# A change to a kernel

A Trainium2 kernel in raw Bass for eight cores. Each change is traced through the code before it is run; then its result is given, and at the end why.

## The inputs

From the reference program:

~~~python
D_MODEL = 1024
BATCH = 1
SEQ = 16384
DEPTH = 1
HEAD_DIM = 64
ATTN_GROUPS = ((128, 1), (512, 4), (2048, 16))
HEADS_PER_GROUP = 4
N_ATTN_HEADS = HEADS_PER_GROUP * len(ATTN_GROUPS)
ATTN_WIDTH = N_ATTN_HEADS * HEAD_DIM
ATTN_OUT_WIDTH = HEADS_PER_GROUP * HEAD_DIM
POOL_WINDOWS = (2, 4, 8, 16)
POOL_GROUP_WIDTH = D_MODEL // 16
POOL_WIDTH = POOL_GROUP_WIDTH * len(POOL_WINDOWS)
N_BRANCHES = 2
IN_WIDTH = 3 * ATTN_WIDTH + POOL_WIDTH + N_BRANCHES * D_MODEL
FFN_HIDDEN = -(-8 * D_MODEL // (3 * 256)) * 256
ROPE_THETA = 10000.0
EPS = 1e-6
NEG_INF = -1e30
kernel_name = "hybrid_dilated_attn_pool_gated_swiglu"
def setup_inputs(seed: int = 0) -> dict:
    key = jax.random.key(seed)
    ks = jax.random.split(key, 13)
    f32 = jnp.float32
    def w(k, shape, fan_in):
        return jax.random.normal(k, shape, f32) * (fan_in ** -0.5)
    def gain(k, n):
        return 1.0 + 0.1 * jax.random.normal(k, (DEPTH, n), f32)
    return {
        "x": jax.random.normal(ks[0], (BATCH, SEQ, D_MODEL), f32),
        "g_pre_mix": gain(ks[1], D_MODEL),
        "w_in": w(ks[2], (DEPTH, D_MODEL, IN_WIDTH), D_MODEL),
        "w_pool_mix": w(ks[3], (DEPTH, len(POOL_WINDOWS), POOL_GROUP_WIDTH, POOL_GROUP_WIDTH), POOL_GROUP_WIDTH),
        "pool_scale": gain(ks[4], POOL_WIDTH),
        "w_proj_attn": w(ks[5], (DEPTH, ATTN_OUT_WIDTH, D_MODEL), ATTN_OUT_WIDTH),
        "w_proj_pool": w(ks[6], (DEPTH, POOL_WIDTH, D_MODEL), POOL_WIDTH),
        "w_out": w(ks[7], (DEPTH, D_MODEL, D_MODEL), D_MODEL),
        "g_post_mix": gain(ks[8], D_MODEL),
        "g_pre_ffn": gain(ks[9], D_MODEL),
        "w_gate_up": w(ks[10], (DEPTH, D_MODEL, 2 * FFN_HIDDEN), D_MODEL),
        "w_down": w(ks[11], (DEPTH, FFN_HIDDEN, D_MODEL), FFN_HIDDEN),
        "g_post_ffn": gain(ks[12], D_MODEL),
    }
~~~

## The kernel

This version passes the check below. Parts that the changes do not touch are left out, as marked.

~~~python
import numpy as np
import concourse.bass as bass
import concourse.mybir as mybir
from concourse.bass_utils import run_bass_kernel_spmd
F32 = mybir.dt.float32
BF16 = mybir.dt.bfloat16
AF = mybir.ActivationFunctionType
ALU = mybir.AluOpType
NCORES = 8
S = 16384
D = 1024
T = S // NCORES
NT = T // 128
HT = 2048
FF = 2816
NJ = FF // 128
EPS = 1e-6
KB = 1024
DEBUG_TAPS = False
class Ev:
    __slots__ = ("sem", "val")
    def __init__(self, sem, val):
        self.sem = sem
        self.val = val
class Eng:
    def __init__(self, name):
        self.name = name
        self.ops = []
        self.meta = []
        self.sem = None
        self.count = 0
        self.seen = {}
    def wait(self, *evs):
        for ev in evs:
            if ev is None:
                continue
            if isinstance(ev, (list, tuple)):
                self.wait(*ev)
                continue
            key = id(ev.sem)
            if self.seen.get(key, 0) >= ev.val:
                continue
            self.seen[key] = ev.val
            sem, val = ev.sem, ev.val
            self.meta.append(("wait", id(sem), val))
            self.ops.append(lambda e, sem=sem, val=val: e.wait_ge(sem, val))
    def op(self, fn, waits=(), signal=True):
        self.wait(*waits)
        if signal:
            self.count += 1
            sem, val = self.sem, self.count
            self.meta.append(("inc", id(sem), 1))
            self.ops.append(lambda e, fn=fn, sem=sem: fn(e).then_inc(sem, 1))
            return Ev(sem, val)
        self.ops.append(lambda e, fn=fn: fn(e))
        return None
    def last(self):
        return Ev(self.sem, self.count) if self.count else None
    def dma(self, out, in_, dsem, waits=(), **kw):
        self.wait(*waits)
        dsem.count += 16
        sem = dsem.sem
        self.meta.append(("inc", id(sem), 16))
        self.ops.append(lambda e, out=out, in_=in_, sem=sem, kw=kw: e.dma_start(out=out, in_=in_, **kw).then_inc(sem, 16))
        return Ev(sem, dsem.count)
class DSem:
    def __init__(self, sem):
        self.sem = sem
        self.count = 0
class Prog:
# ... lines 71 to 83 left out
    def new_sem(self, name):
        cm = self.nc.semaphore(name)
        h = cm.__enter__()
        self._ctx.append(cm)
        return h
    def dsem(self, name):
        return DSem(self.new_sem(name))
    def sb(self, name, shape, dtype, off):
        esz = 2 if dtype == BF16 else 4
        n = 1
        for s_ in shape[1:]:
            n *= s_
        assert off % 32 == 0, (name, off)
        assert off + n * esz <= ARENA_BYTES, (name, off, n * esz)
        self.nsb += 1
        return self.nc.alloc_sbuf_tensor_at("%s_%d" % (name, self.nsb), list(shape), dtype, offset=ARENA_BASE + off)
    def barrier(self):
        evs = [e.last() for e in self.cengs]
        for e in self.engs:
            e.wait(*evs)
# ... lines 104 to 130 left out
            def _(e):
                for f in self.pe.ops:
                    f(e)
            @block.scalar
            def _(e):
                for f in self.act.ops:
                    f(e)
            @block.vector
            def _(e):
                for f in self.dve.ops:
                    f(e)
            @block.gpsimd
            def _(e):
                for f in self.pool.ops:
                    f(e)
            @block.sync
            def _(e):
                for f in self.sp.ops:
                    f(e)
        for cm in reversed(self._ctx):
            cm.__exit__(None, None, None)
ARENA_BASE = 18432
ARENA_BYTES = 229376 - ARENA_BASE
class Ring:
    def __init__(self, items):
        self.items = list(items)
        self.free = [None] * len(self.items)
        self.i = 0
    def get(self):
        k = self.i % len(self.items)
        self.i += 1
        return k, self.items[k], self.free[k]
    def release(self, k, ev):
        self.free[k] = ev
def build_program(taps=(), stop_after=None):
    nc = bass.Bass("TRN2", target_bir_lowering=False)
    def din(name, shape, dt=F32):
        return nc.dram_tensor(name, list(shape), dt, kind="ExternalInput").ap()
# ... lines 169 to 173 left out
    wu_d = din("wu", [2, 128, 8, 128])
    wg_d = din("wg", [8, 128, 2, 8, 128])
    wmix_d = din("wmix", [4, 64, 64])
    wpa_d = din("wpa", [128, 2, D])
    wpp_d = din("wpp", [128, 2, D])
    wout_d = din("wout", [128, 8, D])
    wgu_d = din("wgu", [NJ, 128, 2, 8, 128])
    wdn_d = din("wdn", [128, NJ, D])
    cpk_d = din("cpk", [128, 52])
    gpost_d = din("gpost", [128, D])
    gfin_d = din("gfin", [128, D])
    cos_d = din("cost", [128, HT + T])
    sin_d = din("sint", [128, HT + T])
    ident_d = din("ident", [128, 128])
    rotm_d = din("rotm", [128, 128])
    masks_d = din("masks", [128, 3, 512])
    out_d = nc.dram_tensor("out", [T, D], F32, kind="ExternalOutput").ap()
    x1s_d = nc.dram_tensor("x1s", [T, D], F32, kind="Internal").ap()
    tap_d = {}
    for name, shape, dt in taps:
        tap_d[name] = nc.dram_tensor("tap_" + name, list(shape), dt, kind="ExternalOutput").ap()
    P = Prog(nc)
    pe, act, dve, pool, sp = P.pe, P.act, P.dve, P.pool, P.sp
    d_tap = P.dsem("d_tap")
    def tap(name, ap):
        if name not in tap_d:
            return
        P.barrier()
        nd = len(tap_d[name].shape)
        idx = tuple(slice(None) for _ in range(nd))
        evt = sp.dma(tap_d[name][idx], ap, d_tap)
        for e_ in P.engs:
            e_.wait(evt)
    def finish():
        P.barrier()
        P.run()
        pscm.__exit__(None, None, None)
        return nc
    pscm = nc.psum_tensor("ps", [128, 8, 512], F32)
    ps = pscm.__enter__()
    bank_free = [None] * 8
    o = 0
    def take(nbytes):
        nonlocal o
        r = o
        o += (nbytes + 63) // 64 * 64
        return r
    ident = P.sb("ident", [128, 128], BF16, take(256))
    rotm = P.sb("rotm", [128, 128], BF16, take(256))
# ... lines 223 to 235 left out
    R_HT = take(32 * KB)
    R_K = take(35328)
    R_Q = take(24 * KB)
    R_V = take(36480)
    R_W = take(24 * KB)
    R_WS = take(8 * KB)
    R_ST = take(17 * KB)
    R_ZT = take(8 * KB)
    R_YP = take(8 * KB)
    R_PT = take(4 * KB)
    R_END = o
    assert o + 4 * KB <= ARENA_BYTES, o
    hT = P.sb("hT", [128, 8, 2048], BF16, R_HT)
    kT = [P.sb("kT0", [128, 2, 2176], BF16, R_K),
          P.sb("kT1", [128, 2, 2560], BF16, R_K + 8704),
          P.sb("kT2", [128, 2, 4096], BF16, R_K + 8704 + 10240)]
    KOFF = [1920, 1536, 0]
    qT = P.sb("qT", [128, 6, 2048], BF16, R_Q)
    R_X = R_V + 8 * KB
    v_part = [(0, 16, P.sb("vA0", [128, 16, 4, 64], BF16, R_V)), (16, 48, P.sb("vA1", [128, 32, 4, 64], BF16, R_X)),
              (48, 69, P.sb("vA2", [128, 21, 4, 64], BF16, R_X + 16512))]
    def v_blk(blk):
        for lo, hi, t in v_part:
            if lo <= blk < hi:
                return t[:, blk - lo, :, :]
    d_c = P.dsem("d_const")
    ev_const = act.dma(cpk[:, :], cpk_d[:, :], d_c)
    act.wait(ev_const)
    ev_ms1 = dve.op(lambda e: e.memset(nhalf[:, :], -0.5))
    ev_ms3 = dve.op(lambda e: e.memset(onesb[:, :], 1.0))
    ev_ms4 = dve.op(lambda e: e.memset(wmixb[:, :, :], 0.0))
    pool.wait(ev_ms1)
    dve.wait(ev_const)
    wqk = P.sb("wqk", [128, 12, 8, 128], BF16, R_W)
    wvr = P.sb("wvr", [128, 3, 8, 256], BF16, R_YP)
    wu_t = [P.sb("wu%d" % i, [128, 8, 128], BF16, R_WS + i * 2 * KB) for i in range(2)]
    wld_ev = {}
    wld_sem = {}
    def wload(group, out, in_, waits=()):
        if group not in wld_sem:
            wld_sem[group] = P.dsem("d_w_" + group)
        wld_ev[group] = pool.dma(out, in_, wld_sem[group], waits=list(waits))
    def load_wk(g):
        for c in (6 + 2 * g, 7 + 2 * g):
            wload("wk%d" % g, wqk[:, c, :, :], wk_d[c - 6])
    def load_wv(g):
        wload("wv%d" % g, wvr[:, 2 - g, :, :], wv_d[g])
    def load_wq(g):
        for c in (2 * g, 2 * g + 1):
            wload("wq%d" % g, wqk[:, c, :, :], wq_d[c])
    wload("ident", ident[:, :], ident_d[:, :])
    pe.wait(wld_ev["ident"])
    ss_col = [0]
    rstd_mode = {"act": False}
    def rstd_chain(ev_ss, col):
        if rstd_mode["act"]:
            e1 = act.op(lambda e: e.activation(out=msA[:, col:col + 1], in_=ssA[:, col:col + 1], func=AF.Sqrt, scale=1.0 / D, bias=EPS), waits=[ev_ss])
            return dve.op(lambda e: e.reciprocal(out=rsA[:, col:col + 1], in_=msA[:, col:col + 1]), waits=[e1])
        e1 = pool.op(lambda e: e.tensor_scalar(out=msA[:, col:col + 1], in0=ssA[:, col:col + 1], scalar1=1.0 / D, scalar2=EPS,
                                               op0=ALU.mult, op1=ALU.add), waits=[ev_ss])
        e2 = pool.op(lambda e: e.tensor_tensor(out=rsA[:, col:col + 1], in0=msA[:, col:col + 1], in1=nhalf[:, :], op=ALU.pow), waits=[e1])
        return e2
    NXB = 10
# ... lines 299 to 304 left out
    def sq_accum(in_ap, col, waits, jl=None, st=None):
        jl = junks if jl is None else jl
        st = junk_st if st is None else st
        k = st["i"] % 2
        st["i"] += 1
        ev = act.op(lambda e: e.activation(out=jl[k][:, :], in_=in_ap, func=AF.Square, accum_out=ssA[:, col:col + 1]),
                    waits=list(waits) + [st["ev"][k]])
        st["ev"][k] = ev
        return ev
    d_x = [P.dsem("d_x%d" % i) for i in range(NXB + 4)]
    xst_free = [None] * (NXB + 4)
    xsb_free = [None, None, None]
    tr_ring = Ring([0, 1])
    hTh = P.sb("hTh", [128, 8, 2048], BF16, R_Q)
    NTH = HT // 128
    hTf = P.sb("hTf", [128, 8, 1024], F32, R_HT)
    xld, xcol, xss, xrs, xsc, hev = {}, {}, {}, {}, {}, {}
    def x_buf(i):
        n = i - NTH
        if n < 0:
            return i % NXB, xst[i % NXB][:, :].rearrange("p (a b) -> p a b", a=2)
        if 4 <= n < 8:
            return NXB + n - 4, hTf[:, 2 * (n - 4):2 * (n - 4) + 2, 512:1024]
        return n % 4, xst[n % 4][:, :].rearrange("p (a b) -> p a b", a=2)
    def x_load(i):
        xb, buf = x_buf(i)
        src = xh[i * 128:(i + 1) * 128, :] if i < NTH else xo[(i - NTH) * 128:(i - NTH + 1) * 128, :]
        xld[i] = sp.dma(buf, src.rearrange("p (a b) -> p a b", a=2), d_x[xb], waits=[xst_free[xb]])
    def t_sq(i):
        col = xcol[i] = ss_col[0] % 48
        ss_col[0] += 1
        jk = junk_st["i"] % 2
        junk_st["i"] += 1
        ev = act.op(lambda e: e.activation(out=junks[jk][:, :].rearrange("p (a b) -> p a b", a=2), in_=x_buf(i)[1], func=AF.Square,
                                           accum_out=ssA[:, col:col + 1]), waits=[xld[i], junk_st["ev"][jk]])
        junk_st["ev"][jk] = ev
        if i < NTH:
            xrs[i] = rstd_chain(ev, col)
        else:
            xss[i] = act.op(lambda e: e.activation(out=msA[:, col:col + 1], in_=ssA[:, col:col + 1], func=AF.Sqrt, scale=1.0 / D, bias=EPS), waits=[ev])
    def t_rc(i):
        col = xcol[i]
        xrs[i] = dve.op(lambda e: e.reciprocal(out=rsA[:, col:col + 1], in_=msA[:, col:col + 1]), waits=[xss[i]])
    def t_xs(i, on_act):
        xb, buf = x_buf(i)
        b3, col = i % 3, xcol[i]
        dst = xsb[b3][:, :].rearrange("p (a b) -> p a b", a=2)
        if on_act:
            ev = act.op(lambda e: e.activation(out=dst, in_=buf, func=AF.Copy, scale=rsA[:, col:col + 1]), waits=[xrs[i], xsb_free[b3]])
        else:
            ev = dve.op(lambda e: e.tensor_scalar(out=dst, in0=buf, scalar1=rsA[:, col:col + 1], scalar2=None, op0=ALU.mult),
                        waits=[xrs[i], xsb_free[b3]])
        xst_free[xb] = ev
        xsc[i] = ev
    def t_tr(i):
        b3 = i % 3
        k_, bank, fr = tr_ring.get()
        psb = ps[:, bank, :].bitcast(BF16).rearrange("p (k t) -> p k t", k=8)
        pe.wait(xsc[i], fr)
        for k in range(8):
            ev_tr = pe.op(lambda e, k=k: e.transpose(out=psb[:, k, :], in_=xsb[b3][:, k * 128:(k + 1) * 128], identity=ident[:, :]),
                          signal=(k == 7))
        xsb_free[b3] = ev_tr
        dst, c0 = (hTh, i * 128) if i < NTH else (hT, (i - NTH) * 128)
        ew = [xsc[t] for t in (range(6, NTH) if i < NTH + 8 else range(NTH + 4, NTH + 8))] if i >= NTH else []
        ev_ev = dve.op(lambda e: e.tensor_tensor(out=dst[:, :, c0:c0 + 128], in0=psb,
                                                 in1=gpre[:, :].unsqueeze(2).to_broadcast([128, 8, 128]), op=ALU.mult), waits=[ev_tr] + ew)
        tr_ring.release(k_, ev_ev)
        bank_free[bank] = ev_ev
        hev[i] = ev_ev
    pj_ring = Ring([2, 3, 4, 5, 6, 7])
    def proj_fm(wfn, rhsfn, n, extra_waits=()):
        k_, bank, fr = pj_ring.get()
        pe.wait(fr, bank_free[bank], *extra_waits)
        ev = None
        for k in range(8):
            ev = pe.op(lambda e, k=k: e.matmul(ps[:, bank, 0:n], lhsT=wfn(k), rhs=rhsfn(k), start=(k == 0), stop=(k == 7)),
                       signal=(k == 7))
        return k_, bank, ev
    RS = R_V + 8 * KB
# ... lines 385 to 391 left out
    cs_left = [0, 0]
    def load_tables(b, col0, nuse):
        assert cs_left[b] == 0
        cs_left[b] = nuse
        sp.dma(cs[b][0][:, :], cos_d[:, col0:col0 + 512], d_cs[b], waits=[cs_free[b]])
        return b, sp.dma(cs[b][1][:, :], sin_d[:, col0:col0 + 512], d_cs[b])
    DIL = (1, 4, 16)
    def q_dst(c, b):
        g = c // 2
        if g == 0:
            return qT[:, c, b * 512:(b + 1) * 512]
        n = 512 // DIL[g]
        return qT[:, c, :].rearrange("p (r L) -> p r L", r=DIL[g])[:, :, b * n:(b + 1) * n]
    def k_dst(g, pr, e0, n):
        if g == 0:
            return kT[0][:, pr, e0 - KOFF[0]:e0 - KOFF[0] + n]
        j0 = (e0 - KOFF[g]) // DIL[g]
        return kT[g][:, pr, :].rearrange("p (r L) -> p r L", r=DIL[g])[:, :, j0:j0 + n // DIL[g]]
    rope_state = {"pending": None, "u": 0, "qb_free": [None, None], "t1_free": [None, None], "t2_free": [None, None]}
    def rope_flush():
        pd = rope_state["pending"]
        rope_state["pending"] = None
        if pd is None:
            return
        (ub, n, g, bankA, kA, evA, ev_qb, csb, t0, ev_cs, dst) = pd
        kB, bankB, frB = pj_ring.get()
        ev_rot = pe.op(lambda e: e.matmul(ps[:, bankB, 0:n], lhsT=rotm[:, :], rhs=qb_t[ub][:, 0:n], start=True, stop=True),
                       waits=[ev_qb, frB, bank_free[bankB], wld_ev["rotm"]])
        rope_state["qb_free"][ub] = ev_rot
        ev_t1 = dve.op(lambda e: e.tensor_tensor(out=t1_t[ub][:, 0:n], in0=ps[:, bankA, 0:n], in1=cs[csb][0][:, t0:t0 + n], op=ALU.mult),
                       waits=[evA, ev_qb, ev_cs, rope_state["t1_free"][ub]])
        ev_t2 = dve.op(lambda e: e.tensor_tensor(out=t2_t[ub][:, 0:n], in0=ps[:, bankB, 0:n], in1=cs[csb][1][:, t0:t0 + n], op=ALU.mult),
                       waits=[ev_rot, rope_state["t2_free"][ub]])
        pj_ring.release(kA, ev_t1)
        bank_free[bankA] = ev_t1
        pj_ring.release(kB, ev_t2)
        bank_free[bankB] = ev_t2
        cs_free[csb] = ev_t2
        cs_left[csb] -= 1
        i0, i1 = t1_t[ub][:, 0:n], t2_t[ub][:, 0:n]
        if g:
            i0, i1 = (t.rearrange("p (j r) -> p r j", r=DIL[g]) for t in (i0, i1))
        ev_o = pool.op(lambda e: e.tensor_tensor(out=dst, in0=i0, in1=i1, op=ALU.add), waits=[ev_t1, ev_t2])
        rope_state["t1_free"][ub] = ev_o
        rope_state["t2_free"][ub] = ev_o
        rope_state["out"] = ev_o
    def rope_unit(chunk, src, n, g, tab, dst, waits, t0=0):
        u = rope_state["u"]
        rope_state["u"] += 1
        ub = u % 2
        k_, bank, ev = proj_fm(lambda k: wqk[:, chunk, k, :], lambda k: src[:, k, :], n, waits)
        ev_qb = act.op(lambda e: e.activation(out=qb_t[ub][:, 0:n], in_=ps[:, bank, 0:n], func=AF.Copy),
                       waits=[ev, rope_state["qb_free"][ub]])
        rope_flush()
        rope_state["pending"] = (ub, n, g, bank, k_, ev, ev_qb, tab[0], t0, tab[1], dst)
    def v_block(wv_tile, g, tok_ap_fn, blk, extra_waits=(), evac="act"):
        k_, bank, fr = pj_ring.get()
        pe.wait(fr, bank_free[bank], *extra_waits)
        ev = None
        for k in range(8):
            ev = pe.op(lambda e, k=k: e.matmul(ps[:, bank, 0:256], lhsT=tok_ap_fn(k), rhs=wv_tile[:, 2 - g, k, :], start=(k == 0), stop=(k == 7)),
                       signal=(k == 7))
        src = ps[:, bank, 0:256].rearrange("p (h d) -> p h d", h=4)
        if evac == "act":
            ev2 = act.op(lambda e: e.activation(out=v_blk(blk), in_=src, func=AF.Copy), waits=[ev])
        else:
            ev2 = dve.op(lambda e: e.tensor_copy(out=v_blk(blk), in_=src), waits=[ev])
        pj_ring.release(k_, ev2)
        bank_free[bank] = ev2
        return ev2
    def blk_idx(g, s_, m):
        if g == 0:
            return 48 if m == 0 else 31 + m
        if g == 1:
            return 49 + s_ if m == 0 else 16 + 4 * s_ + (m - 1)
        return 53 + s_ if m == 0 else s_
    def k_halo(tab, g, e0, n, t0=0):
        return [lambda pr=pr: rope_unit(6 + 2 * g + pr, hTh[:, :, e0:e0 + n], n, g, tab, k_dst(g, pr, e0, n),
                                        [wld_ev["wk%d" % g], [hev[t] for t in range(e0 // 128, (e0 + n) // 128)]], t0) for pr in range(2)]
    def v_halo(g, r, evac):
        v_block(wvr, g, lambda k: hTh[:, k, KOFF[g] + r:2048:DIL[g]], blk_idx(g, r, 0), extra_waits=[wld_ev["wv%d" % g]], evac=evac)
    for i in range(4):
        x_load(i)
    tab_h = [load_tables(0, 0, 2)]
    for i in range(4, NXB):
        x_load(i)
    tab_h.append(load_tables(1, 512, 2))
    wplan = {0: [lambda: load_wk(2)], 1: [lambda: wload("rotm", rotm[:, :], rotm_d[:, :])], 4: [lambda: load_wv(2)],
             8: [lambda: load_wk(1)], 10: [lambda: load_wk(0)], 12: [lambda: load_wv(1)], 14: [lambda: load_wv(0)],
             16: [lambda: load_wq(0)], 17: [lambda: load_wq(2)], 18: [lambda: load_wq(1)]}
    k2 = []
    for s_ in range(NTH + 3):
        if s_ < NTH:
            t_sq(s_)
        for f in wplan.get(s_, ()):
            f()
        if 0 <= s_ - 3:
            t_tr(s_ - 3)
            if s_ >= 7 and s_ % 4 == 3:
                k2 = k_halo(tab_h[s_ // 4 - 1], 2, 512 * (s_ // 4 - 1), 512)
            if k2:
                k2.pop(0)()
            elif s_ >= 9 and s_ % 4 == 1:
                rope_flush()
                if s_ == 9:
                    tab_h.append(load_tables(0, 1024, 2))
                if s_ == 13:
                    tab_h.append(load_tables(1, 1536, 6))
        i = s_ - 2
        if 0 <= i < NTH:
            t_xs(i, i % 3 == 0)
            if i + NXB < NTH:
                x_load(i + NXB)
            if 10 <= i < 14:
                x_load(NTH + i - 10)
    xst_free[NXB:] = [[xsc[t] for t in range(6, NTH)]] * 4
    for n in range(4, 8):
        x_load(NTH + n)
    k2 = k_halo(tab_h[3], 2, 1536, 512)
    k1 = k_halo(tab_h[3], 1, 1536, 512)
    k0 = k_halo(tab_h[3], 0, 1920, 128, 384)
    own = NTH
    own_k = [0]
    def own_tick():
        k = own_k[0]
        own_k[0] += 1
        if 0 <= k - 1 < NT:
            t_rc(own + k - 1)
        if 0 <= k - 3 < NT:
            t_tr(own + k - 3)
        if 0 <= k - 2 < NT:
            n = k - 2
            t_xs(own + n, True)
            if n < 4:
                x_load(own + n + 8)
            elif 8 <= n < 12:
                x_load(own + n + 4)
        if k < NT:
            t_sq(own + k)
    k2[0]()
    own_tick()
    k2[1]()
    for r in range(16):
        v_halo(2, r, "dve")
        if r == 1:
            rope_flush()
            tab_own = load_tables(0, HT, 12)
        if r % 3 == 2:
            own_tick()
        if r == 5:
            for c in range(2):
                wload("wu", wu_t[c][:, :, :], wu_d[c])
    k1[0]()
    own_tick()
    k1[1]()
    for r in range(4):
        v_halo(1, r, "dve")
        if r == 1:
            rope_flush()
    own_tick()
    for f in k0:
        f()
    v_halo(0, 0, "dve")
    own_tick()
    rope_flush()
    for c in range(2):
        k_, bank, ev = proj_fm(lambda k, c=c: wu_t[c][:, k, :], lambda k: hTh[:, k, 2032:2048], 16, [wld_ev["wu"]])
        ev2 = dve.op(lambda e, c=c, bank=bank: e.tensor_copy(out=uh[:, c, :], in_=ps[:, bank, 0:16]), waits=[ev])
        pj_ring.release(k_, ev2)
        bank_free[bank] = ev2
    ev_hTh = pe.last()
    pool.wait(ev_hTh)
    L = 2064
    LH = 1040
    Xc = [P.sb("X0", [128, L], F32, R_ST + 8256), P.sb("X1", [128, L], F32, R_ST)]
    Yc = [P.sb("Y0", [128, LH], F32, R_X + 8 * KB), P.sb("Y1", [128, LH], F32, R_ST + 8256)]
# ... lines 568 to 572 left out
    def u_unit(c, b):
        k_, bank, ev = proj_fm(lambda k: wu_t[c][:, k, :], lambda k: hT[:, k, b * 512:(b + 1) * 512], 512)
        ev2 = act.op(lambda e: e.activation(out=Xc[c][:, 16 + b * 512:16 + (b + 1) * 512], in_=ps[:, bank, 0:512], func=AF.Copy),
                     waits=[ev])
        pj_ring.release(k_, ev2)
        bank_free[bank] = ev2
        ev_X[c].append(ev2)
    wload("masks", masks[:, :, :], masks_d[:, :, :])
    for g in range(4):
        c, hf = g // 2, g % 2
        wload("wmix", wmixb[64 * hf:64 * hf + 64, c, 64 * hf:64 * hf + 64], wmix_d[g, :, :], waits=[ev_ms4])
    rope_ev = {}
    for b in range(4):
        tab = tab_own
        order = (6, 10, 7, 11, 8, 9, 0, 4, 1, 5, 2, 3) if b < 3 else (10, 4, 11, 5, 8, 2, 9, 3, 6, 0, 7, 1)
        for n, c in enumerate(order):
            g = c // 2 % 3
            dst = q_dst(c, b) if c < 6 else k_dst(g, c % 2, HT + b * 512, 512)
            rope_unit(c, hT[:, :, b * 512:(b + 1) * 512], 512, g, tab, dst,
                      [wld_ev["w%s%d" % ("q" if c < 6 else "k", g)], [hev[own + 4 * b + t] for t in range(4)]])
            rope_ev[order[n - 1]] = rope_state["out"]
            if n == 0 and b < 3:
                tab_own = load_tables((b + 1) % 2, HT + (b + 1) * 512, 12)
            if b < 2 and n % 2 == 1 and n < 10:
                own_tick()
            if b == 1 and n == 11:
                act.wait(pe.last())
                dve.wait(pe.last(), act.last())
                for c2 in range(2):
                    ev_X[c2].append(dve.op(lambda e, c2=c2: e.tensor_copy(out=Xc[c2][:, 0:16], in_=uh[:, c2, :])))
            if b > 1 and n % 3 == 2:
                u_unit(b - 2, n // 3)
    assert own_k[0] == NT + 3
    rope_flush()
    rope_ev[order[-1]] = rope_state["out"]
    ev_qk = pe.last()
    ev_rope = [ev_qk, dve.last(), pool.last()]
    def window_half(eng, c, hh):
        Y, Z, X, t0 = Yc[c], Zc[c], Xc[c], 1024 * hh
        n = 4 if c else 2
        st = {}
        def y1():
            st[0] = eng.op(lambda e: e.tensor_tensor(out=Y[:, 1:LH], in0=X[:, t0 + 1:t0 + LH], in1=X[:, t0:t0 + LH - 1], op=ALU.add),
                           waits=ev_X[c] + [ev_z0 if c else None, ev_wz[c]])
        def z1():
            p0 = 0 if c else 64
            st[1] = eng.op(lambda e: e.tensor_tensor(out=Z[p0:128, 3:LH], in0=Y[p0:128, 3:LH], in1=Y[p0:128, 1:LH - 2], op=ALU.add), waits=[st[0]])
        def y2():
            st[2] = eng.op(lambda e: e.tensor_tensor(out=Y[:, 7:LH], in0=Z[:, 7:LH], in1=Z[:, 3:LH - 4], op=ALU.add), waits=[st[1]])
        def z2():
            st[3] = eng.op(lambda e: e.tensor_tensor(out=Z[64:128, 15:LH], in0=Y[64:128, 15:LH], in1=Y[64:128, 7:LH - 8], op=ALU.add), waits=[st[2]])
        def mean(p0):
            S = Z if p0 else Y
            p1 = p0 + 64
            ev = dve.op(lambda e: e.scalar_tensor_tensor(out=zT[p0:p1, c, t0:t0 + 1024], in0=S[p0:p1, 16:LH], scalar=invw[p0:p1, c:c + 1],
                                                         in1=X[p0:p1, t0 + 16:t0 + LH], op0=ALU.mult, op1=ALU.subtract), waits=[st[n - 1]])
            if hh == 0:
                ev = dve.op(lambda e: e.tensor_tensor(out=S[p0:p1, 16:32], in0=S[p0:p1, 16:32], in1=invc[p0:p1, c, :], op=ALU.mult), waits=[ev])
                ev = dve.op(lambda e: e.tensor_tensor(out=zT[p0:p1, c, 0:16], in0=S[p0:p1, 16:32], in1=X[p0:p1, 16:32], op=ALU.subtract), waits=[ev])
            ev_wz[c] = ev
        return [y1, z1, y2, z2][:n], [lambda: mean(0), lambda: mean(64)]
    ev_z0 = []
    ev_wz = [None, None]
    def v_own(g, s_, m, evac="act"):
        if g == 0:
            cols = slice((m - 1) * 128, m * 128)
        elif g == 1:
            cols = slice(512 * (m - 1) + s_, 512 * m, 4)
        else:
            cols = slice(s_, 2048, 16)
        v_block(wvr, g, lambda k: hT[:, k, cols], blk_idx(g, s_, m), evac=evac)
    def pool_mix(c, b):
        k_, bank, fr = pj_ring.get()
        ev = pe.op(lambda e: e.matmul(ps[:, bank, 0:512], lhsT=wmixb[:, c, :], rhs=zT[:, c, b * 512:(b + 1) * 512], start=True, stop=True),
                   waits=[fr, bank_free[bank], wld_ev["wmix"], ev_wz[c]])
        ev2 = act.op(lambda e: e.activation(out=ypool[:, c, b * 512:(b + 1) * 512], in_=ps[:, bank, 0:512], func=AF.Copy,
                                            scale=pscale[:, c:c + 1]), waits=[ev])
        pj_ring.release(k_, ev2)
        bank_free[bank] = ev2
    acc = P.sb("acc", [128, 2, 2, 2048], F32, R_W)
    PT = [P.sb("PT%d" % i, [128, 2, 512], BF16, off) for i, off in enumerate((R_END, R_END + 2 * KB, R_X + 6 * KB, R_YP))]
    pt_free = [None] * 4
    def pt_slot(u):
        return u % 3 if u < 18 or u % 3 < 2 else 3
    s_ring = Ring([(0, 1), (2, 3)])
    o_ring = Ring([4, 5])
    pj_ring = Ring([6, 7])
    dve.wait(wld_ev["masks"])
    def kcol(g, s_, slot, prev):
        m = 0 if prev else 1
        if g == 0:
            kb = 4 * s_ + slot + m
            return slice(kb * 128, (kb + 1) * 128), blk_idx(0, 0, kb)
        if g == 1:
            return slice(s_ * 640 + 128 * (slot + m), s_ * 640 + 128 * (slot + m + 1)), blk_idx(1, s_, slot + m)
        r = 4 * s_ + slot
        return slice(r * 256 + 128 * m, r * 256 + 128 * (m + 1)), blk_idx(2, r, m)
    def att_scores(u):
        g, s_, half, pr = units[u]
        ks, (b0, b1), frS = s_ring.get()
        pe.wait(frS, bank_free[b0], bank_free[b1], rope_ev[2 * g + pr], rope_ev[6 + 2 * g + pr])
        for sl in range(2):
            slot = 2 * half + sl
# ... lines 676 to 683 left out
        k3 = pt_slot(u)
        ev_e = act.op(lambda e: e.activation(out=PT[k3][:, :, :], in_=ps[:, b0:b0 + 2, :], func=AF.Exp, scale=0.125), waits=[ev, pt_free[k3]])
        s_ring.release(ks, ev_e)
        bank_free[b0] = ev_e
# ... lines 688 to 691 left out
    def att_apply(u):
        g, s_, half, pr = units[u]
        k3 = pt_slot(u)
        ko, bank, frO = o_ring.get()
# ... lines 696 to 720 left out
        if g == 2:
            ev2 = act.op(lambda e: e.activation(out=dst, in_=src, func=AF.Copy), waits=[ev])
            acc0[0] = ev2
        else:
            ev2 = dve.op(lambda e: e.tensor_tensor(out=dst, in0=src, in1=dst, op=ALU.add), waits=[ev, acc0[0]])
            if g == 0 and half:
                acc_ev[(pr, s_)] = ev2
# ... lines 728 to 736 left out
    def norm_inv(b):
        tok = slice(b * 512, (b + 1) * 512)
        ev_ln = act.op(lambda e: e.activation(out=acc[:, 1, :, tok], in_=acc[:, 1, :, tok], func=AF.Ln), waits=[acc_ev[(0, b)], acc_ev[(1, b)]])
        norm_ev[b] = act.op(lambda e: e.activation(out=acc[:, 1, :, tok], in_=acc[:, 1, :, tok], func=AF.Exp, scale=-1.0), waits=[ev_ln])
    def norm_mul(b):
        tok = slice(b * 512, (b + 1) * 512)
        ev_oT[b] = dve.op(lambda e: e.tensor_tensor(out=oT2[:, :, tok], in0=acc[:, 0, :, tok], in1=acc[:, 1, :, tok], op=ALU.mult),
                          waits=[norm_ev[b], acc_ev[(0, b)], acc_ev[(1, b)], ev_q2])
# ... lines 745 to 884 left out
    def pair_ap(pr_):
        return ps[:, pr_[0]:pr_[0] + 2, :].rearrange("p a b -> p (a b)")
    x1_store_ev = {}
    h2_ev = {}
    def wout_stage1(i):
        b = i % 4
        ev_x = sp.dma(xin[b][:, :], xo[i * 128:(i + 1) * 128, :], d_xi[b], waits=[xin_free[b]] + ev_merge)
        kp, pr_, frp = pair_ring.get()
        pe.wait(frp, bank_free[pr_[0]], bank_free[pr_[1]], ev_wo, ev_mT[i // 4])
        ev = None
        for hf in range(2):
            for k in range(8):
                ev = pe.op(lambda e, k=k, hf=hf, pr_=pr_: e.matmul(ps[:, pr_[0] + hf, :], lhsT=mT[:, k, i * 128:(i + 1) * 128], rhs=wout[:, k, hf * 512:(hf + 1) * 512],
                                                                  start=(k == 0), stop=(k == 7)), signal=(k == 7 and hf == 1))
        return (i, b, kp, pr_, ev, ev_x)
    def norm_part(pr_, ev_mm, col, gvec, ev_g, b):
        yap = pair_ap(pr_)
        ev_sq = sq_accum(yap, col, [ev_mm], junks2, junk_st2)
        ev_rs = rstd_chain(ev_sq, col)
        ev_t = dve.op(lambda e: e.scalar_tensor_tensor(out=tb[b][:, :], in0=yap, scalar=rsA[:, col:col + 1], in1=gvec[:, :], op0=ALU.mult, op1=ALU.mult),
                      waits=[ev_rs, tb_free[b], ev_g])
        return ev_t
    def add_part(ev_t, xres, ev_xres, outbuf, out_free, b):
        ev_o = pool.op(lambda e: e.tensor_tensor(out=outbuf[:, :], in0=tb[b][:, :], in1=xres[:, :], op=ALU.add), waits=[ev_t, ev_xres, out_free])
        tb_free[b] = ev_o
        return ev_o
    def norm_res(pr_, ev_mm, col, gvec, ev_g, xres, ev_xres, outbuf, out_free, b):
        ev_t = norm_part(pr_, ev_mm, col, gvec, ev_g, b)
        ev_o = add_part(ev_t, xres, ev_xres, outbuf, out_free, b)
        return ev_t, ev_o
    def wout_stage2a(st):
        (i, b, kp, pr_, ev_mm, ev_x) = st
        col = ss_col[0] % 48
        ss_col[0] += 1
        ev_t = norm_part(pr_, ev_mm, col, gpost, ev_gp, i % 3)
        pair_ring.release(kp, ev_t)
        bank_free[pr_[0]] = ev_t
        bank_free[pr_[1]] = ev_t
        return (i, b, ev_t, ev_x)
    def wout_stage2add(st):
        (i, b, ev_t, ev_x) = st
        xb = i % 3
        ev_o = add_part(ev_t, xin[b], ev_x, x1b[xb], x1b_free[xb], i % 3)
        xin_free[b] = ev_o
        ev_st = sp.dma(x1s_d[i * 128:(i + 1) * 128, :], x1b[xb][:, :], d_x1o[xb], waits=[ev_o])
        x1_store_ev[i] = ev_st
        return (i, xb, ev_o, ev_st)
    def wout_stage2b1(st):
        (i, b, ev_o, ev_st) = st
        col2 = ss_col[0] % 48
        ss_col[0] += 1
        ev_sq = sq_accum(x1b[b][:, :], col2, [ev_o], junks2, junk_st2)
        ev_rs = rstd_chain(ev_sq, col2)
        return (i, b, ev_st, col2, ev_rs)
    def wout_stage2b2(st):
        (i, b, ev_st, col2, ev_rs) = st
        b2 = i % 2
        ev_xs = dve.op(lambda e: e.tensor_scalar(out=xs2[b2][:, :], in0=x1b[b][:, :], scalar1=rsA[:, col2:col2 + 1], scalar2=None, op0=ALU.mult),
                       waits=[ev_rs, xs2_free[b2]])
        x1b_free[b] = [ev_xs, ev_st]
        return (i, b2, ev_xs)
    def wout_stage2tr(st):
        (i, b2, ev_xs) = st
        k_, bank, fr = tr_ring2.get()
# ... lines 949 to 1000 left out
    def issue_gu(idx):
        hf, j = loads[idx]
        b = idx % 3
        ld_ev[idx] = pool.dma(wgu[b][:, :, :, :], wgu_d[j], d_gu[b], waits=[gu_free[b], ev_wout])
    ld_ev[0], ld_ev[1] = boot_ev
    def last_tile(pr_, evh, xres, ev_x, b):
        c0 = ss_col[0] % 46
# ... lines 1008 to 1024 left out
    def wgu_buf(idx):
        return wgu_boot[idx] if idx < 2 else wgu[idx % 3]
    ev_ff = [None, None]
    for hf in range(2):
        for j in range(NJ):
# ... lines 1030 to 1036 left out
            for b in range(2):
# ... lines 1038 to 1050 left out
                if hf == 0 and fu <= 6:
# ... lines 1052 to 1055 left out
                    if fu == 5:
                        obuf_free = [x1b_free[0], x1b_free[1]]
                es = act.op(lambda e, ub=ub, ba=ba: e.activation(out=sa[ub][:, :], in_=ps[:, ba, :], func=AF.Silu), waits=[e1, sa_free[ub]])
                ef = dve.op(lambda e, ub=ub, bb=bb, j=j, b=b: e.tensor_tensor(out=ffT[:, j, b * 512:(b + 1) * 512], in0=ps[:, bb, :], in1=sa[ub][:, :], op=ALU.mult),
                            waits=[es, e2])
# ... lines 1061 to 1067 left out
        for il in range(8):
# ... lines 1069 to 1093 left out
            out_evs.append(ev_out)
        dve.wait(pe.last())
    for e_ in P.engs:
        e_.wait(*out_evs[-4:])
# ... lines 1098 to 1100 left out
def _rope_tables():
# ... lines 1102 to 1110 left out
    C = np.ascontiguousarray(cos[:, i].T)
    Sn = np.ascontiguousarray((sin[:, i] * sgn[None, :]).T)
    return C, Sn
_PROG_CACHE = {}
def _host_inputs(x, g_pre_mix, w_in, w_pool_mix, pool_scale, w_proj_attn, w_proj_pool, w_out,
# ... lines 1116 to 1119 left out
    def chunks(wcols, n):
        nc_ = wcols.shape[1] // n
        return np.ascontiguousarray(wcols.reshape(8, 128, nc_, n).transpose(2, 1, 0, 3))
    wq = chunks(w_in[:, 0:768], 128)
    wk = chunks(w_in[:, 768:1536], 128)
    wv = chunks(w_in[:, 1536:2304], 256)
    wu = chunks(w_in[:, 2304:2560], 128)
# ... lines 1127 to 1138 left out
    def fm(g):
        return np.ascontiguousarray(np.asarray(g, f).reshape(8, 128).T)
# ... lines 1141 to 1148 left out
    C, Sn = _rope_tables()
    ident = np.eye(128, dtype=f)
    rotm = np.zeros((128, 128), f)
# ... lines 1152 to 1157 left out
    mP = (kk >= qq).astype(f)
    common = dict(wq=wq, wk=wk, wv=wv, wu=wu, wg=wg, wmix=wmix, wpa=wpa, wpp=wpp, wout=wout, wgu=wgu, wdn=wdn,
                  gpost=gpost, gfin=gfin, ident=ident, rotm=rotm)
    in_maps = []
    for c in range(NCORES):
        mH = mP if c > 0 else np.zeros_like(mP)
        masks = np.stack([np.concatenate([mC, mC, m0, m1], axis=1) for m0, m1 in ((mP, mP), (mH, mP), (mH, mH))], axis=1)
        xo = x[c * T:(c + 1) * T]
        xh_ = x[c * T - HT:c * T] if c > 0 else np.zeros((HT, D), f)
        tpos = np.arange(16, dtype=f) + c * T
        cnt = np.minimum(tpos[None, :] + 1.0, wpart[:, None])
        invc = np.ascontiguousarray((1.0 / cnt).astype(f).reshape(2, 128, 16).transpose(1, 0, 2))
        m = dict(common)
        m.update(xh=np.ascontiguousarray(xh_), xo=np.ascontiguousarray(xo), masks=masks, cpk=np.concatenate([gpre, gffn, pscale, invw, invc.reshape(128, 32)], axis=1),
                 cost=np.ascontiguousarray(C[:, c * T:c * T + HT + T]), sint=np.ascontiguousarray(Sn[:, c * T:c * T + HT + T]))
        in_maps.append(m)
    return in_maps
def kernel(x, g_pre_mix, w_in, w_pool_mix, pool_scale, w_proj_attn, w_proj_pool, w_out,
           g_post_mix, g_pre_ffn, w_gate_up, w_down, g_post_ffn):
    in_maps = _host_inputs(x, g_pre_mix, w_in, w_pool_mix, pool_scale, w_proj_attn, w_proj_pool, w_out,
                           g_post_mix, g_pre_ffn, w_gate_up, w_down, g_post_ffn)
    nc = build_program()
    res = run_bass_kernel_spmd(nc, in_maps, core_ids=list(range(NCORES)))
    out = np.concatenate([np.asarray(r["out"], np.float32) for r in res.results], axis=0)
    return out.reshape(1, S, D)
~~~

## The check

Each version is built for the chip and then run in the instruction-level simulator with its race detector on. The run must end, and the outputs must be finite and agree with the reference within bounds. A version can fail by a data race, a semaphore race, a deadlock, NaN or inf, wrong values, a read of memory that it has not written, or a refusal by the build. The simulator fills memory that was never written with NaN and refuses most reads of bytes that still belong to an earlier tile.

## Change 1, to the kernel above

~~~diff
--- before.py
+++ after.py
@@ -182,8 +182,8 @@
     cpk_d = din("cpk", [128, 52])
     gpost_d = din("gpost", [128, D])
     gfin_d = din("gfin", [128, D])
-    cos_d = din("cost", [128, HT + T])
-    sin_d = din("sint", [128, HT + T])
+    cos_d = din("cost", [128, HT + T + 512])
+    sin_d = din("sint", [128, HT + T + 512])
     ident_d = din("ident", [128, 128])
     rotm_d = din("rotm", [128, 128])
     masks_d = din("masks", [128, 3, 512])
@@ -260,7 +260,6 @@
                 return t[:, blk - lo, :, :]
     d_c = P.dsem("d_const")
     ev_const = act.dma(cpk[:, :], cpk_d[:, :], d_c)
-    act.wait(ev_const)
     ev_ms1 = dve.op(lambda e: e.memset(nhalf[:, :], -0.5))
     ev_ms3 = dve.op(lambda e: e.memset(onesb[:, :], 1.0))
     ev_ms4 = dve.op(lambda e: e.memset(wmixb[:, :, :], 0.0))
@@ -315,7 +314,10 @@
     xst_free = [None] * (NXB + 4)
     xsb_free = [None, None, None]
     tr_ring = Ring([0, 1])
-    hTh = P.sb("hTh", [128, 8, 2048], BF16, R_Q)
+    hTs = P.sb("hTs", [128, 8, 1024], BF16, R_Q)
+    hTc = P.sb("hTc", [128, 8, 512], BF16, R_Q + 16 * KB)
+    str_pe = {}
+    ev_hc = {}
     NTH = HT // 128
     hTf = P.sb("hTf", [128, 8, 1024], F32, R_HT)
     xld, xcol, xss, xrs, xsc, hev = {}, {}, {}, {}, {}, {}
@@ -365,13 +367,19 @@
             ev_tr = pe.op(lambda e, k=k: e.transpose(out=psb[:, k, :], in_=xsb[b3][:, k * 128:(k + 1) * 128], identity=ident[:, :]),
                           signal=(k == 7))
         xsb_free[b3] = ev_tr
-        dst, c0 = (hTh, i * 128) if i < NTH else (hT, (i - NTH) * 128)
-        ew = [xsc[t] for t in (range(6, NTH) if i < NTH + 8 else range(NTH + 4, NTH + 8))] if i >= NTH else []
+        dst, c0 = (hTs, i % 8 * 128) if i < NTH else (hT, (i - NTH) * 128)
+        if i >= NTH:
+            ew = [xsc[t] for t in (range(6, NTH) if i < NTH + 8 else range(NTH + 4, NTH + 8))]
+        else:
+            ew = [str_pe.get(i - 8), str_pe.get(("k", i // 4 - 2)), ev_hc.get(i - 8)]
         ev_ev = dve.op(lambda e: e.tensor_tensor(out=dst[:, :, c0:c0 + 128], in0=psb,
                                                  in1=gpre[:, :].unsqueeze(2).to_broadcast([128, 8, 128]), op=ALU.mult), waits=[ev_tr] + ew)
         tr_ring.release(k_, ev_ev)
         bank_free[bank] = ev_ev
         hev[i] = ev_ev
+    def t_hc(i):
+        c0 = i % 8 * 128
+        ev_hc[i] = act.op(lambda e: e.activation(out=hTc[:, :, i:512:16], in_=hTs[:, :, c0 + 96:c0 + 128], func=AF.Copy), waits=[hev[i]])
     pj_ring = Ring([2, 3, 4, 5, 6, 7])
     def proj_fm(wfn, rhsfn, n, extra_waits=()):
         k_, bank, fr = pj_ring.get()
@@ -429,7 +437,9 @@
         cs_free[csb] = ev_t2
         cs_left[csb] -= 1
         i0, i1 = t1_t[ub][:, 0:n], t2_t[ub][:, 0:n]
-        if g:
+        if g < 0:
+            i0, i1 = (t.rearrange("p (r j) -> p r j", r=4) for t in (i0, i1))
+        elif g:
             i0, i1 = (t.rearrange("p (j r) -> p r j", r=DIL[g]) for t in (i0, i1))
         ev_o = pool.op(lambda e: e.tensor_tensor(out=dst, in0=i0, in1=i1, op=ALU.add), waits=[ev_t1, ev_t2])
         rope_state["t1_free"][ub] = ev_o
@@ -465,51 +475,20 @@
         if g == 1:
             return 49 + s_ if m == 0 else 16 + 4 * s_ + (m - 1)
         return 53 + s_ if m == 0 else s_
-    def k_halo(tab, g, e0, n, t0=0):
-        return [lambda pr=pr: rope_unit(6 + 2 * g + pr, hTh[:, :, e0:e0 + n], n, g, tab, k_dst(g, pr, e0, n),
-                                        [wld_ev["wk%d" % g], [hev[t] for t in range(e0 // 128, (e0 + n) // 128)]], t0) for pr in range(2)]
+    def k_stream(q, pr):
+        c0 = q % 2 * 512
+        dst = kT[2][:, pr, :].rearrange("p (r L) -> p r L", r=16)[:, 4 * q:4 * q + 4, 0:128]
+        rope_unit(10 + pr, hTs[:, :, c0:c0 + 512], 512, -1, tab_h[q], dst, [wld_ev["wk2"], [hev[t] for t in range(4 * q, 4 * q + 4)]])
+        str_pe[("k", q)] = pe.last()
+    def v_stream(r):
+        c0 = r % 8 * 128
+        v_block(wvr, 2, lambda k: hTs[:, k, c0:c0 + 128], blk_idx(2, r, 0), extra_waits=[wld_ev["wv2"], hev[r]], evac="act" if r % 4 == 0 else "dve")
+        str_pe[r] = pe.last()
+    def k_halo(g, pr):
+        n = 512 if g else 128
+        rope_unit(6 + 2 * g + pr, hTc[:, :, 512 - n:512], n, g, tab_n, k_dst(g, pr, HT - n, n), [wld_ev["wk%d" % g], ev_hc[NTH - 1]], 512 - n)
     def v_halo(g, r, evac):
-        v_block(wvr, g, lambda k: hTh[:, k, KOFF[g] + r:2048:DIL[g]], blk_idx(g, r, 0), extra_waits=[wld_ev["wv%d" % g]], evac=evac)
-    for i in range(4):
-        x_load(i)
-    tab_h = [load_tables(0, 0, 2)]
-    for i in range(4, NXB):
-        x_load(i)
-    tab_h.append(load_tables(1, 512, 2))
-    wplan = {0: [lambda: load_wk(2)], 1: [lambda: wload("rotm", rotm[:, :], rotm_d[:, :])], 4: [lambda: load_wv(2)],
-             8: [lambda: load_wk(1)], 10: [lambda: load_wk(0)], 12: [lambda: load_wv(1)], 14: [lambda: load_wv(0)],
-             16: [lambda: load_wq(0)], 17: [lambda: load_wq(2)], 18: [lambda: load_wq(1)]}
-    k2 = []
-    for s_ in range(NTH + 3):
-        if s_ < NTH:
-            t_sq(s_)
-        for f in wplan.get(s_, ()):
-            f()
-        if 0 <= s_ - 3:
-            t_tr(s_ - 3)
-            if s_ >= 7 and s_ % 4 == 3:
-                k2 = k_halo(tab_h[s_ // 4 - 1], 2, 512 * (s_ // 4 - 1), 512)
-            if k2:
-                k2.pop(0)()
-            elif s_ >= 9 and s_ % 4 == 1:
-                rope_flush()
-                if s_ == 9:
-                    tab_h.append(load_tables(0, 1024, 2))
-                if s_ == 13:
-                    tab_h.append(load_tables(1, 1536, 6))
-        i = s_ - 2
-        if 0 <= i < NTH:
-            t_xs(i, i % 3 == 0)
-            if i + NXB < NTH:
-                x_load(i + NXB)
-            if 10 <= i < 14:
-                x_load(NTH + i - 10)
-    xst_free[NXB:] = [[xsc[t] for t in range(6, NTH)]] * 4
-    for n in range(4, 8):
-        x_load(NTH + n)
-    k2 = k_halo(tab_h[3], 2, 1536, 512)
-    k1 = k_halo(tab_h[3], 1, 1536, 512)
-    k0 = k_halo(tab_h[3], 0, 1920, 128, 384)
+        v_block(wvr, g, lambda k: hTc[:, k, KOFF[g] - 1536 + r:512:DIL[g]], blk_idx(g, r, 0), extra_waits=[wld_ev["wv%d" % g], ev_hc[NTH - 1]], evac=evac)
     own = NTH
     own_k = [0]
     def own_tick():
@@ -521,41 +500,67 @@
             t_tr(own + k - 3)
         if 0 <= k - 2 < NT:
             n = k - 2
-            t_xs(own + n, True)
+            t_xs(own + n, n % 2 == 0 or n > 5)
             if n < 4:
                 x_load(own + n + 8)
             elif 8 <= n < 12:
                 x_load(own + n + 4)
         if k < NT:
             t_sq(own + k)
-    k2[0]()
-    own_tick()
-    k2[1]()
-    for r in range(16):
-        v_halo(2, r, "dve")
-        if r == 1:
+    for i in range(6):
+        x_load(i)
+    tab_h = [load_tables(0, 0, 2)]
+    for i in range(6, NXB):
+        x_load(i)
+    tab_h.append(load_tables(1, 512, 2))
+    wplan = {0: [lambda: load_wk(2)], 1: [lambda: wload("rotm", rotm[:, :], rotm_d[:, :])], 2: [lambda: load_wv(2)],
+             9: [lambda: load_wk(1)], 11: [lambda: load_wv(1)], 13: [lambda: load_wk(0)], 15: [lambda: load_wv(0)],
+             17: [lambda: load_wq(2)], 18: [lambda: load_wq(1)], 19: [lambda: load_wq(0)], 22: [lambda: [wload("wu", wu_t[c][:, :, :], wu_d[c]) for c in range(2)]]}
+    for s_ in range(NTH + 9):
+        if s_ < NTH:
+            t_sq(s_)
+        for f in wplan.get(s_, ()):
+            f()
+        i = s_ - 2
+        if 0 <= i < NTH:
+            t_xs(i, i % 2 == 0)
+            if i + NXB < NTH:
+                x_load(i + NXB)
+            if 10 <= i < 14:
+                x_load(NTH + i - 10)
+        if i == NTH - 1:
+            xst_free[NXB:] = [[xsc[t] for t in range(6, NTH)]] * 4
+            for n in range(4, 8):
+                x_load(NTH + n)
+        if 0 <= s_ - 3 < NTH:
+            t_tr(s_ - 3)
+        if 0 <= s_ - 4 < NTH:
+            t_hc(s_ - 4)
+        if 0 <= s_ - 6 < NTH:
+            v_stream(s_ - 6)
+        if 7 <= s_ < 21 and s_ % 4 in (3, 0):
+            k_stream((s_ - 7) // 4, (s_ + 1) % 4)
+        if s_ >= 9 and s_ % 4 == 1 and s_ <= 21:
             rope_flush()
-            tab_own = load_tables(0, HT, 12)
-        if r % 3 == 2:
+            if s_ <= 13:
+                tab_h.append(load_tables((s_ - 9) // 4, 1024 + 128 * (s_ - 9), 2))
+            elif s_ == 17:
+                tab_n = load_tables(0, HT + T, 4)
+            else:
+                tab_own = load_tables(1, HT, 12)
+        if s_ in (21, 22):
+            k_halo(1, s_ - 21)
+        if s_ in (23, 24):
+            for r in (2 * s_ - 46, 2 * s_ - 45):
+                v_halo(1, r, "dve")
+        if s_ >= NTH:
             own_tick()
-        if r == 5:
-            for c in range(2):
-                wload("wu", wu_t[c][:, :, :], wu_d[c])
-    k1[0]()
-    own_tick()
-    k1[1]()
-    for r in range(4):
-        v_halo(1, r, "dve")
-        if r == 1:
-            rope_flush()
-    own_tick()
-    for f in k0:
-        f()
+    for pr in range(2):
+        k_halo(0, pr)
     v_halo(0, 0, "dve")
-    own_tick()
     rope_flush()
     for c in range(2):
-        k_, bank, ev = proj_fm(lambda k, c=c: wu_t[c][:, k, :], lambda k: hTh[:, k, 2032:2048], 16, [wld_ev["wu"]])
+        k_, bank, ev = proj_fm(lambda k, c=c: wu_t[c][:, k, :], lambda k: hTc[:, k, 496:512], 16, [wld_ev["wu"]])
         ev2 = dve.op(lambda e, c=c, bank=bank: e.tensor_copy(out=uh[:, c, :], in_=ps[:, bank, 0:16]), waits=[ev])
         pj_ring.release(k_, ev2)
         bank_free[bank] = ev2
@@ -584,7 +589,7 @@
     rope_ev = {}
     for b in range(4):
         tab = tab_own
-        order = (6, 10, 7, 11, 8, 9, 0, 4, 1, 5, 2, 3) if b < 3 else (10, 4, 11, 5, 8, 2, 9, 3, 6, 0, 7, 1)
+        order = (10, 11, 8, 9, 6, 7, 4, 5, 2, 3, 0, 1) if b < 3 else (10, 4, 11, 5, 8, 2, 9, 3, 6, 0, 7, 1)
         for n, c in enumerate(order):
             g = c // 2 % 3
             dst = q_dst(c, b) if c < 6 else k_dst(g, c % 2, HT + b * 512, 512)
@@ -592,7 +597,7 @@
                       [wld_ev["w%s%d" % ("q" if c < 6 else "k", g)], [hev[own + 4 * b + t] for t in range(4)]])
             rope_ev[order[n - 1]] = rope_state["out"]
             if n == 0 and b < 3:
-                tab_own = load_tables((b + 1) % 2, HT + (b + 1) * 512, 12)
+                tab_own = load_tables(b % 2, HT + (b + 1) * 512, 12)
             if b < 2 and n % 2 == 1 and n < 10:
                 own_tick()
             if b == 1 and n == 11:
@@ -606,7 +611,7 @@
     rope_flush()
     rope_ev[order[-1]] = rope_state["out"]
     ev_qk = pe.last()
-    ev_rope = [ev_qk, dve.last(), pool.last()]
+    ev_rope = [ev_qk, dve.last(), pool.last(), ev_const]
     def window_half(eng, c, hh):
         Y, Z, X, t0 = Yc[c], Zc[c], Xc[c], 1024 * hh
         n = 4 if c else 2
@@ -1164,12 +1169,15 @@
         masks = np.stack([np.concatenate([mC, mC, m0, m1], axis=1) for m0, m1 in ((mP, mP), (mH, mP), (mH, mH))], axis=1)
         xo = x[c * T:(c + 1) * T]
         xh_ = x[c * T - HT:c * T] if c > 0 else np.zeros((HT, D), f)
+        xh_ = xh_.reshape(128, 16, D).transpose(1, 0, 2).reshape(HT, D)
+        tab = [t[:, c * T:c * T + HT + T] for t in (C, Sn)]
+        tab = [np.concatenate([t[:, :HT].reshape(128, 128, 16).transpose(0, 2, 1).reshape(128, HT), t[:, HT:], t[:, 1536:HT]], axis=1) for t in tab]
         tpos = np.arange(16, dtype=f) + c * T
         cnt = np.minimum(tpos[None, :] + 1.0, wpart[:, None])
         invc = np.ascontiguousarray((1.0 / cnt).astype(f).reshape(2, 128, 16).transpose(1, 0, 2))
         m = dict(common)
         m.update(xh=np.ascontiguousarray(xh_), xo=np.ascontiguousarray(xo), masks=masks, cpk=np.concatenate([gpre, gffn, pscale, invw, invc.reshape(128, 32)], axis=1),
-                 cost=np.ascontiguousarray(C[:, c * T:c * T + HT + T]), sint=np.ascontiguousarray(Sn[:, c * T:c * T + HT + T]))
+                 cost=np.ascontiguousarray(tab[0]), sint=np.ascontiguousarray(tab[1]))
         in_maps.append(m)
     return in_maps
 def kernel(x, g_pre_mix, w_in, w_pool_mix, pool_scale, w_proj_attn, w_proj_pool, w_out,
~~~

### Trace

1. Hunks in order, without judgement.
- `cos_d`/`sin_d` widen by 512 columns.
- `act.wait(ev_const)` is removed; `ev_rope` later gains `ev_const`.
- `hTh` becomes `hTs` (16 KiB at `R_Q`) and `hTc` (8 KiB at `R_Q + 16 KB`), with dictionaries `str_pe` and `ev_hc`.
- `t_tr` writes `hTs` at `i % 8 * 128` with new waits. `t_hc` copies 32 columns per tile into `hTc`.
- `rope_flush` gains `g < 0`.
- `k_stream`, `v_stream`, `k_halo` and `v_halo` replace the old halo functions.
- `own_tick` alternates engines for `t_xs` up to n = 5, and later tiles stay on ACT.
- The main loop is rewritten: 25 trips, weight loads moved, explicit flushes moved.
- The `order` list and table buffers for own tokens change.
- The host permutes `xh_` and the tables.

2. Constants. Does ACT read `cpk` too early? `dve.wait(ev_const)` stays, so DVE's `gpre` reads are covered. The printed ACT read of `pscale` in `pool_mix` waits on a matmul that waits `ev_wz[c]`, a DVE event issued after that DVE wait. That read is ordered. Other uses of `ev_rope` are in unprinted lines.

3. Host permutation. Row `i*128 + j` of `xh_` becomes token `16*j + i`, so tile i is residue i. `v_stream(r)` reads tile r in j order, as the old `hTh[:, k, r:2048:16]` did, and writes block 53 + r. The table's first 2048 columns get the same (r, j) order. The `k_stream` destination is `[4q:4q+4, 0:128]`, with i0/i1 split `(r j)`, r=4: shapes 128 × 4 × 128 agree. The last 512 table columns are tokens 1536..2047 in natural order, matching `hTc`, and HT + T = 4096 is the start column used by `tab_n`. `k_halo(0, pr)` uses n = 128 and t0 = 384. Values match.

4. `hTc`. `hTc[:, :, i:512:16]` has 32 columns for each i from 0 to 15; the input `c0+96:c0+128` has 32. Column 16m+i is token 1536+16m+i. All 512 columns are written before the `ev_hc[15]` wait. The event is the latest of an ACT sequence, and ACT's queue is strict FIFO per the Trainium skill's PSUM page. The final `uh` matmul reads 496:512 after `k_halo` has waited on the same event.

5. `hTs` reuse. Tile 8 overwrites tile 0's columns at trip 11. Its waits are `str_pe.get(0)` (issued trip 6), `("k", 0)` (final at trip 8) and `ev_hc[0]` (trip 4). For tile 15 at trip 18: `str_pe[7]` trip 13, `("k", 1)` trip 12, `ev_hc[7]` trip 11. All exist when looked up, so no `get` returns None for i ≥ 8. Later `qT` writes by Pool wait `ev_hTh`, which follows the last PE reads; the ACT reads precede them through `ev_hc[15]`.

6. Tables. Buffer 0: q=0 uses 2, flushed at trip 9, reloaded 1024; q=2 flushed at trip 17, reloaded for `tab_n` with 4 uses. Buffer 1: q=1 flushed at 13, reloaded 1536; q=3 flushed at 21, reloaded for `tab_own` with 12 uses. The 4 `tab_n` uses end before b=0 asks for buffer 0. `assert cs_left[b] == 0` holds on each load.

7. Ticks. Trips 16..24 give 9, and b=0,1 give 5 each: 19 = `NT + 3`. Own `xsb` slots: tile 16 uses slot 1 at trip 18, last used by tile 13, transposed at trip 16. DVE's `tensor_scalar` into SBUF bf16 with an SBUF pointer scalar is the same form as the halo branch, and it waits `xrs`.

8. PSUM ring `pj_ring`, banks 2..7, six slots. A rope unit takes bank A, but releases it only in `rope_flush`: `pj_ring.release(kA, ev_t1)`. Is every pending unit flushed before six later `get()` calls? In the stream: at trip 7 `k_stream(0,0)` takes a slot; trip 8 takes v, A, then the flush's rot. Three later gets. That distance is safe.

9. The tail trips. Counting gets from trip 6 as number 0: trip 6 is 0; trip 7 1,2; trip 8 3,4,5; trip 9 6,7; trip 10 8. The four-trip cycle adds eight gets, so trip 19 is 25,26, trip 20 is 27,28,29, and trip 21 is v 30, flush 31, `k_halo(1,0)` 32. Trip 22, `k_halo(1,1)`: projection 33, flush of pr 0 34. Number 33 is slot 3, bank 5, and the unit is now pending.

10. Who flushes it? The explicit flush requires `s_ % 4 == 1 and s_ <= 21`, so it does not fire at 22, 23 or 24. Trip 23 calls `v_halo` twice (35, 36), trip 24 twice (37, 38). `own_tick` takes only `tr_ring`. After the loop, `k_halo(0, 0)` runs `rope_unit`, whose first action is `proj_fm`: get 39, and 39 − 33 = 6, slot 3, bank 5 again. The removed code had `if r == 1: rope_flush()` between those V blocks, which kept the distance short.

11. What does that matmul wait on? `pe.wait(fr, bank_free[bank], *extra_waits)`. `free[3]` and `bank_free[5]` still hold get 27's evacuation, that is `v_stream(14)` on DVE. The extra waits are `wk0` and `ev_hc[15]`. None names `ev_t1` of the pending unit, which is not yet emitted. Only afterwards does `rope_unit` call `rope_flush()`, emitting `ev_t1 = dve.op(... in0=ps[:, bankA, 0:n] ...)` with `bankA` = 5, n = 512, waiting on `evA`, `ev_qb`, `ev_cs` and `t1_free`.

12. Is there some indirect order? PE's waits for gets 34..38 point at evacuations of earlier users, and `t1` follows these in DVE program order, so they cannot imply it. `t1` waits on old `evA`, not on the new projection. DVE thus reads bank 5 columns 0..511 while PE writes columns 0..127, with no semaphore between. The Trainium skill's PSUM page says a TensorE write and a VectorE read of the same bank and quadrant must be guarded. Even when PE finishes first, `t1` multiplies another unit's projection and group-1 K halo is wrong.

13. Remaining places, briefly. `k_halo(0,1)` is get 40; the flush for `k_halo(1,1)` is 41, and later distances are short. Weights at `R_WS` and wvr have their own event waits. Could the run stop earlier? Every looked-up event exists, and the stale waits are already reachable, so no cycle appears in the printed lines.

14. Weighing. The one fault found is the reuse of bank 5 by `k_halo(0, 0)` before the pending `k_halo(1, 1)` is read. It is unordered on every schedule; wrong K values are its consequence and would be met later than the race detector. Forecast: a data race on PSUM.

Verdict before the run: it fails with a data race (chance of passing: 4 in 100).

### Result

The version failed with a data race.

~~~text
PsumBankConflict: PSUM bank conflict (core 0): DVE READ(ps) and the earlier PE WRITE(ps) both use PSUM bank 5, partitions 0-31, and nothing orders them: the earlier instruction is PE instruction #433 and engine DVE is only synchronized with PE instructions through #425.
Prior Instruction I-639 :  PE Matmult out=[dt.float32@ps_set+2560:[[4096, 128], [1, 128]]] in=[dt.bfloat16@hTc_40_82_set+3968:[[4096, 128], [1, 128]], dt.bfloat16@wqk_20_62_set+7040:[[12288, 128], [1, 128]]] start_tensor_calc=False stop_tensor_calc=True tile_size=(128, 128) tile_position=(0, 0)  update:S[p_tensor]++1
Current Instruction I-7586 : DVE TensorTensor out=[dt.float32@t1_1_49_91_set:[[512, 128], [1, 512]]] in=[dt.float32@ps_set+2560:[[4096, 128], [1, 512]], dt.float32@cos0_42_84_set:[[512, 128], [1, 512]]] op=AluOpType.mult  update:S[p_vector]++1
~~~

## Trying a fix

Steps 9 to 12 found this fault. PE #433, weight offset 7040 (chunk 6, k=7), ends `k_halo(0, 0)`'s projection. I-7586 is the pending `k_halo(1, 1)`'s `ev_t1`, reading bank 5; DVE knows PE only through #425. A flush before the ring wraps is needed.

~~~diff
--- before.py
+++ after.py
@@ -554,4 +554,6 @@
             for r in (2 * s_ - 46, 2 * s_ - 45):
                 v_halo(1, r, "dve")
+            if s_ == 23:
+                rope_flush()
         if s_ >= NTH:
             own_tick()
~~~

The flush becomes get 37 and frees slot 3 at trip 23. `k_halo(0, 0)` moves to get 40, slot 4, bank 6, whose previous holder, rotation 34, was released at trip 22. The later unit is pending over three gets at most, and `tab_n` still has four uses. The earlier get shifts the banks of the next three gets, but `free` and `bank_free` follow them. The remaining risk is a later fault in unprinted lines or in overlays that the first message hid. Chance of passing: 88 in 100.

The patched version passed the check.

The pass confirms that a flush at trip 23 removes the reported conflict and that no second fault showed in the simulator; the patched version was not run on a chip. The patch cures the fault. A flush after both V blocks of trip 24 would be too late: its rotation would itself draw get 39, slot 3, with the same stale free event, and write bank 5 before `ev_t1` is issued. A flush at trip 23 before its two `v_halo` calls would also come before the slot is drawn again.

## Why change 1 failed

The deciding rule is the one in the Trainium skill's PSUM page: a TensorE write and a VectorE read must be guarded by bank and quadrant, not by address. Before the change, `if r == 1: rope_flush()` between the group-1 V blocks released the pending slot before the ring came round to it.

On a chip the fault would do harm: a collision where the accesses overlap, or otherwise the group-0 projection read as group-1 in columns 0 to 127 (not run).

The trace in hindsight. The forecast was right. Steps 9 to 11 decided it, and the message confirms the bank and both instructions.

Step 13 is false in "`k_halo(0,1)` is get 40; the flush for `k_halo(1,1)` is 41". That flush runs inside `k_halo(0, 0)`, so it is get 40 and `k_halo(0,1)` is get 41. The finding does not depend on it.

The result leaves step 2's unprinted uses of `ev_rope` unseen. The patched version raised no fault in the simulator over steps 3 to 7.

To carry over. When a change moves work between a deferred flush and the ring it releases, count the ring gets that follow the pending unit's own get until the flush releases its slot, the rotation's get inside that flush included. If the count reaches the ring's size, the slot is handed out again with a stale free event.
